# A change to a kernel

A Trainium2 kernel in raw Bass. Each change is traced through the code before it is run; then its result is given, and at the end why.

## The inputs

From the reference program:

~~~python
D_MODEL = 1024
BATCH = 1
SEQ = 1024
DEPTH = 4
DEC_BATCH = 8
DEC_SEQ = 1
PAST_LEN = 1024
PAGE_SIZE = 128
N_MIXERS = 3
N_RET = (DEPTH + 2) // 3
N_DIFF = (DEPTH + 1) // 3
N_LRU = DEPTH // 3
RET_HEADS = 4
RET_DK = 256
RET_DV = 512
RET_QK = RET_HEADS * RET_DK
RET_V = RET_HEADS * RET_DV
RET_CHUNK = 128
DIFF_HEADS = 8
DIFF_DK = 64
DIFF_DV = 2 * DIFF_DK
DIFF_QK = DIFF_HEADS * 2 * DIFF_DK
DIFF_V = DIFF_HEADS * DIFF_DV
Q_BLOCK = 128
LRU_WIDTH = 1536
LRU_BLOCKS = 12
LRU_BW = LRU_WIDTH // LRU_BLOCKS
CONV_W = 4
LRU_C = 8.0
NORM_EPS = 1e-6
kernel_name = 'hybrid_ret_diffattn_rglru_step'
~~~

The reference program's inputs, by name, type and shape:

~~~text
x_prompt: float32 [1, 1024, 1024]
x_sample: float32 [8, 1, 1024]
state_ret: float32 [2, 8, 4, 256, 512]
cache_k: float32 [1, 80, 128, 8, 128]
cache_v: float32 [1, 80, 128, 8, 128]
page_table: int32 [8, 8]
state_lru_h: float32 [1, 8, 1536]
state_lru_conv: float32 [1, 8, 3, 1536]
norm_g: float32 [4, 1024]
ret_w_in: float32 [2, 1024, 6144]
ret_w_out: float32 [2, 2048, 1024]
diff_w_in: float32 [1, 1024, 4096]
diff_q_gain: float32 [1, 64]
diff_k_gain: float32 [1, 64]
diff_lam_q1: float32 [1, 64]
diff_lam_k1: float32 [1, 64]
diff_lam_q2: float32 [1, 64]
diff_lam_k2: float32 [1, 64]
diff_sub_gain: float32 [1, 128]
diff_w_out: float32 [1, 1024, 1024]
lru_w_in: float32 [1, 1024, 3072]
lru_conv_w: float32 [1, 4, 1536]
lru_conv_b: float32 [1, 1536]
lru_wa: float32 [1, 12, 128, 128]
lru_ba: float32 [1, 1536]
lru_wx: float32 [1, 12, 128, 128]
lru_bx: float32 [1, 1536]
lru_lambda: float32 [1, 1536]
lru_w_out: float32 [1, 1536, 1024]
~~~

## The kernel

This version passes the check below. Parts that the changes do not touch are left out, as marked.

~~~python
from contextlib import ExitStack
import math
import numpy as np
import concourse.bass as bass
from concourse import mybir
P = 128
D_MODEL = 1024
SEQ = 1024
NS = 8
T = SEQ + NS
KT = D_MODEL // P
CHUNKS = [(0, 384), (384, 384), (768, 264)]
# ... lines 13 to 17 left out
RH, RDK, RDV = 4, 256, 512
# ... lines 19 to 21 left out
RET_UNITS = RH * RU_IN + RU_OUT
DH, DV = 8, 128
PAGES = 8
LAM_INIT = 0.8 - 0.6 * math.exp(-0.3 * 1)
DIFF_IN, DIFF_OUT = 32, 8
LRU_W, LRU_B = 1536, 12
LRU_IN, LRU_OUT = 24, 16
# ... lines 29 to 33 left out
AX = mybir.AxisListType
# ... lines 35 to 56 left out
        self.eng, self.sem, self.n, self.off = eng, sem, 0, 0
# ... lines 58 to 62 left out
        self.at, self.per = self.n, per
        self.off = (i - start) * per
    def done(self, rounds):
        assert self.n - self.at == self.per, (self.n - self.at, self.per)
        self.n = self.at + self.per * rounds
        self.off = 0
class Pos:
    def __init__(self, base, i=0, per=0):
        self.base, self.i, self.per = base, i, per
    def at(self, k):
        return self.base + k if self.per == 0 else self.i * self.per + (self.base + k)
    def half(self, k):
        return (self.base + k) // 2 if self.per == 0 else self.i * (self.per // 2) + (self.base + k) // 2
class Arena:
    def __init__(self, ap, size):
        self.ap, self.size, self.at = ap, size, 0
    def take(self, *shape):
        n = int(np.prod(shape))
        assert self.at + n <= self.size, f"arena: {self.at + n} of {self.size}"
        v = self.ap[:, self.at:self.at + n]
        self.at += n
        names = "abcd"[:len(shape)]
        if len(shape) > 1:
            kw = {names[i]: shape[i] for i in range(1, len(shape))}
            v = v.rearrange(f"p ({' '.join(names)}) -> p {' '.join(names)}", **kw)
        return v
UNIT_AT = [0, RET_UNITS, RET_UNITS + DIFF_IN + DIFF_OUT, RET_UNITS + DIFF_IN + DIFF_OUT + LRU_IN + LRU_OUT]
# ... lines 90 to 94 left out
def trunk(nc, A, LAYERS=4):
    ctx = ExitStack()
    with ctx:
        def sb(name, shape, dt=F32):
            return ctx.enter_context(nc.sbuf_tensor(name, shape, dt))
        def sem(name):
            return ctx.enter_context(nc.semaphore(name))
# ... lines 102 to 107 left out
        ident, ones = sb("ident", [P, P]), sb("ones", [P, P])
# ... lines 109 to 141 left out
        def hold(eng, x):
            eng.sem_inc(held[x], 1)
# ... lines 144 to 149 left out
        def split_hi(act, unit, raw, j, kt=KT):
# ... lines 151 to 153 left out
        def split_lo(pool, unit, j, kt=KT):
            pool.wait_ge(w_hi, unit.at(j) + 1)
            pool.tensor_tensor(Wl[:, j % 2, 0:kt * P], wraw[:, j % 2, 0:kt * P],
                               Wh[:, j % 2, 0:kt * P].bitcast(F32), ALU.subtract).then_inc(w_lo, 1)
            pool.wait_ge(w_lo, unit.at(j) + 1)
            pool.sem_inc(raw_free, 1)
        def unit_bank(j, c):
            return bank[(j + c) % 2]
        def unit_chunk(pe, unit, j, c, f, kt=KT, ks=None, new_h=False):
# ... lines 163 to 201 left out
        def norm_pe(pe, layer, c):
# ... lines 203 to 207 left out
            nc.tensor.matmul(NB[:, 0:w], ones[:, :], ss[:, c0:c0 + w], start=True, stop=True).then_inc(nrm_ps, 1)
# ... lines 209 to 261 left out
        def residual_dve(dve, unit, j, m, c, final, sqb, sqn):
# ... lines 263 to 266 left out
            nc.vector.tensor_tensor(x, unit_bank(j, c)[:, 0:w], x, ALU.add).then_inc(unit_ev, 1)
# ... lines 268 to 277 left out
        al = arena()
# ... lines 279 to 285 left out
        def input_sp(sp):
            sp.sem_inc(raw_free, CR)
# ... lines 288 to 338 left out
        def input_dve(dve, ch):
            nc.vector.memset(ones[:, :], 1.0).then_inc(const_ms, 1)
# ... lines 341 to 401 left out
        al = arena()
# ... lines 403 to 449 left out
        CREDITS = [(x, 1) for x in (r_tr, r_te, r_sc, r_sd, r_qd, r_o, r_st, r_su, r_sq, r_rs, r_on,
# ... lines 451 to 454 left out
        def done(n):
            return n + 2
        def ret_sp(sp, lay):
# ... lines 458 to 464 left out
            def value_rows(h, bs):
                n8, ntr = Pos(8 * RH * j_, h, 8), Pos(RTR * RH * j_, h, RTR)
                if 0 in bs:
# ... lines 468 to 470 left out
                    sp.wait_ge(r_vst, Pos(RH * j_, h, 1).at(0) * 16 + 16)
                for b in bs:
                    if b >= 4:
                        sp.wait_ge(r_sn, done(n8.at(b - 4)))
                    sp.dma_start(vbr[:, b % 4, :], v_d[b:b + 1, :].to_broadcast([P, RDV])).then_inc(r_vld[b % 4], 16)
# ... lines 476 to 629 left out
        def ret_pe(pe, lay):
            f = FILL_AT[lay]
            with pe.Fori(0, RH) as h:
                unit, raw, n1, n8, ntr = ret_places(lay, h)
                for s in range(36):
# ... lines 635 to 691 left out
                    if t == 10:
                        pe.wait_ge(r_fs, done(n1.at(0)))
                        for d in range(4):
                            last = nc.tensor.matmul(SC[:, 160:160 + NS], ones[:, :], sq_s[:, d, :], start=(d == 0),
                                                    stop=(d == 3))
                        last.then_inc(r_fin, 1)
        def ret_act(act, lay):
            j_ = lay // 3
            with act.Fori(0, RH) as h:
                unit, raw, n1, n8, ntr = ret_places(lay, h)
                n2, n4, n6 = (Pos(x * RH * j_, h, x) for x in (2, 4, 6))
                for s in range(36):
# ... lines 704 to 726 left out
                    for b in (range(4) if s == 12 else [t] if 4 <= t < NS else []):
                        act.wait_ge(r_sst[b % 4], n2.at(b // 4) * 16 + 16)
# ... lines 729 to 732 left out
                    if 0 <= t - 2 < NBLK:
                        r = t - 2
                        act.wait_ge(r_tr, done(ntr.at(18 + r)))
                        act.wait_ge(r_on_st[r % 2], n4.at(r // 2) * 16 + 16)
# ... lines 737 to 746 left out
                    if 0 <= t - 1 < NS:
                        b = t - 1
                        act.wait_ge(r_hc, n1.at(0) * 16 + 16)
                        act.wait_ge(r_sld[b % 4], n2.at(b // 4) * 16 + 16)
# ... lines 751 to 770 left out
        def ret_dve(dve, ch, lay):
            with dve.Fori(0, RH) as h:
                unit, raw, n1, n8, ntr = ret_places(lay, h)
                n2 = Pos(2 * RH * (lay // 3), h, 2)
                ch.loop(h, 0, RCH)
                for s in range(36):
# ... lines 777 to 793 left out
                    if 0 <= t - 1 < NBLK:
# ... lines 795 to 800 left out
                        else:
                            dve.wait_ge(r_su, prior(n8.at(r)))
                            nc.vector.scalar_tensor_tensor(St[:, 0, :], St[:, 0, :], gamC, SB0[:, :], ALU.mult, ALU.add)
                            nc.vector.scalar_tensor_tensor(St[:, 1, :], St[:, 1, :], gamC, SB1[:, :], ALU.mult,
                                                           ALU.add).then_inc(r_su, 1)
# ... lines 806 to 808 left out
                    if 0 <= t < NBLK:
# ... lines 810 to 813 left out
                        nc.vector.tensor_tensor(qdT[:, t % 2, :, :], qT[:, :, t * P:(t + 1) * P],
                                                qdec.rearrange("p (x n) -> p x n", x=1).to_broadcast([P, 2, P]),
                                                ALU.mult).then_inc(r_qd, 1)
                    if 0 <= t - 1 < NS:
                        b = t - 1
                        dve.wait_ge(r_vld[b % 4], n2.at(b // 4) * 16 + 16)
                        dve.wait_ge(r_sg, done(n8.at(b)))
                        for x in range(2):
                            last = nc.vector.scalar_tensor_tensor(sring[:, b % 4, x, :], vbr[:, b % 4, :],
                                                                  kT[:, x, SEQ + b:SEQ + b + 1], sring[:, b % 4, x, :],
                                                                  ALU.mult, ALU.add)
# ... lines 825 to 830 left out
                    if t == 11:
                        dve.wait_ge(r_fin, done(n1.at(0)))
                        rsqrt(dve, ch, SC[:, 160:160 + NS], 1.0 / RDV, rs_s[:, :], nt)
                        nc.vector.tensor_tensor(so[:, :, :], so[:, :, :],
                                                rs_s[:, :].rearrange("p (x n) -> p x n", x=1).to_broadcast([P, 4, NS]),
                                                ALU.mult).then_inc(r_fo, 1)
            ch.done(RH)
        def ret_pool(pool, lay):
            with pool.Fori(0, RH) as h:
                unit = Pos(UNIT_AT[lay], h, RU_IN)
                for j in range(RU_IN):
                    split_lo(pool, unit, j + 1)
        PG = PAGES * P
        TX = SEQ + P
        al = arena()
# ... lines 846 to 851 left out
        kring, vring = al.take(2, PG), al.take(2, PG)
        prod = al.take(TX)
        dgst = al.take(2, WMAX)
# ... lines 855 to 860 stand in the diff
        lamv = sc2[:, 0, 0, 0:256].rearrange("p (a d) -> p a d", a=4)
        lam2, negl = al.take(2), al.take(1)
        ptab = al.take(NS * PAGES)
        ppk = al.take(3 * NS)
        assert A["cache_k"].shape[1] <= 128 and PAGES <= 9
        rsk, rsn, ktmp = al.take(18), al.take(18), al.take(2, 18)
        stok, sbt = al.take(2, PAGES, NS), al.take(PAGES)
        pTs = al.take(9 * NS)
# ... lines 869 to 876 left out
        DTR, DOB = bank[4], bank[5]
# ... lines 878 to 880 left out
        d_tr, d_te = sem("d_tr"), sem("d_te")
        d_kn = sem("d_kn")
        d_qs = sem("d_qs")
        d_t3, d_ns, d_nr, d_nn, d_ng = (sem(x) for x in ("d_t3", "d_ns", "d_nr", "d_nn", "d_ng"))
        d_qst, d_qb = sem("d_qst"), sem("d_qb")
# ... lines 886 to 891 stand in the diff
        d_o, d_sq, d_rs, d_on = sem("d_o"), sem("d_sq"), sem("d_rs"), sem("d_on")
        d_th = sem("d_th")
        d_gst, d_ost = sems("d_gst", 2), sems("d_ost", 2)
# ... lines 895 to 901 stand in the diff
        SLABS = {5: [0], 6: [1, 2], 7: [3, 4], 8: [5], 9: [6, 7]}
# ... lines 903 to 909 stand in the diff
            for s in range(12):
                if attn:
                    out += [("V", x) for x in V_AT.get(s, [])]
                if attn and 1 <= s <= 8:
                    out += [("B", s - 1, x) for x in range((s - 1) // 4 + 1)]
                if proj:
# ... lines 916 to 922 stand in the diff
        class Round:
            def __init__(self, i, proj, attn, dyn):
                uses = diff_uses(proj, attn)
                self.i, self.proj, self.attn = i, proj, attn
                def pos(base, per):
                    return Pos(base, i, per) if dyn else Pos(base + per * i)
                self.unit = pos(UNIT_AT[1], 4)
                self.n1, self.n2, self.n3, self.n4, self.n8 = (pos(0, x) for x in (1, 2, 3, 4, 8))
                self.p1, self.p4, self.p8, self.p16 = (pos(-x, x) for x in (1, 4, 8, 16))
                self.base = Pos(DN0 - DN, i, DN) if dyn else Pos(0 if i == 0 else DN0 + (i - 1) * DN)
                self.tr = lambda *use: self.base.at(uses.index(use))
        def diff_rounds(eng, body, ch=None):
            body(Round(0, True, False, False))
            with eng.Fori(1, DH) as i:
                if ch is not None:
                    ch.loop(i, 1, DCH_PER)
                body(Round(i, True, True, True))
            if ch is not None:
                ch.done(DH - 1)
            body(Round(DH, False, True, False))
        def diff_sp(sp):
            win, wout = A["diff_w_in"][0], A["diff_w_out"][0]
            def weights(h, j):
                load_w(sp, Pos(RAW_AT[1], h, 4), j, w_block(win, 0, KT, h * P + COLS[j] * D_MODEL))
            def slab(cache, ring, ld, used, n8, h, b):
                sp.wait_ge(used, n8.at(b) + 1)
                hold(sp, "sp")
                for p in range(PAGES):
# ... lines 951 to 957 left out
            def query_rows(r):
                sp.wait_ge(d_qs, done(r.n2.at(0)))
                sp.dma_start(q_d, qtk[0:NS, SEQ:TX]).then_inc(d_qst, 16)
                sp.wait_ge(d_qst, r.n1.at(0) * 16 + 16)
                sp.dma_start(qb[:, :, :].rearrange("p b d -> p (b d)"),
                             q_d.rearrange("(a b) d -> a (b d)", a=1).to_broadcast([P, NS * P])).then_inc(d_qb, 16)
            def body(r, last_proj=False):
                i = r.i
                for what, x in (("V", 0), ("V", 1), ("K", 0), ("K", 1), ("W", 2), ("V", 2), ("W", 3), ("V", 3), ("V", 4), ("V", 5), ("V", 6), ("N", 0), ("V", 7), ("Q", 0), ("K", 2), ("K", 3), ("K", 4), ("K", 5), ("K", 6), ("N", 1), ("K", 7)):
                    if what == "V" and r.attn:
                        slab(A["cache_v"], vring, d_vld, d_vu, r.p8, i - 1, x)
                    if what == "K" and r.proj:
                        slab(A["cache_k"], kring, d_kld, d_ku, r.n8, i, x)
                    if what == "Q" and r.proj:
                        query_rows(r)
                    if what == "W" and r.proj:
                        weights(i, x)
                    if what == "N" and r.proj and not last_proj:
                        weights(i + 1, x)
                    if what == "N" and last_proj:
                        load_w(sp, Pos(RAW_AT[1] + 32), x, w_block(wout, 0, KT, x * P))
# ... lines 979 to 986 left out
            sp.dma_start(gqb, A["diff_q_gain"].to_broadcast([P, 64])).then_inc(d_ld, 16)
            sp.dma_start(gkb, A["diff_k_gain"].to_broadcast([P, 64])).then_inc(d_ld, 16)
            for x, name in enumerate(("diff_lam_q1", "diff_lam_k1", "diff_lam_q2", "diff_lam_k2")):
                sp.dma_start(lamv[:, x, :], A[name].to_broadcast([P, 64])).then_inc(d_ld, 16)
# ... lines 991 to 993 left out
            body(Round(0, True, False, False))
            with sp.Fori(1, DH - 1) as i:
                body(Round(i, True, True, True))
            body(Round(DH - 1, True, True, False), True)
            body(Round(DH, False, True, False))
            out_sp(sp, 1, wout, UNIT_AT[1] + 32, RAW_AT[1] + 32, [(4, 0)], diff_stage_wait, loaded=2,
                   after=lru_setup_sp if LAYERS > 2 else None)
        def diff_stage_wait(sp, lay):
            for x in range(2):
                sp.wait_ge(d_gst[x], 16 * DH * (2 - x) + 16)
                sp.wait_ge(d_ost[x], 16 * 4 * DH + 16)
            for x in (d_kst, d_vst, d_sst):
                sp.wait_ge(x, 16 * DH + 16)
            sp.wait_ge(d_rows, 32 * DH + 16)
            sp.wait_ge(d_sfo, done(DH - 1))
            sp.wait_ge(d_te, done(DN0 + (DH - 1) * DN + len(diff_uses(False, True)) - 1))
        def diff_pe(pe):
            def body(r):
                def bank_free(*use):
                    pe.wait_ge(d_te, prior(r.tr(*use)))
                def scores(t):
                    pe.wait_ge(d_mx, prior(r.p16.at(2 * t)))
                    W = (t + 1) * P
                    for a in range(0, W, 512):
                        e = min(W, a + 512)
                        for m in range(2):
                            last = nc.tensor.matmul(SSC[m][:, a:e], qf[64 * m:64 * m + 64, t * P:(t + 1) * P],
                                                    kf[64 * m:64 * m + 64, a:e], start=True, stop=True)
                            if e == W:
                                last.then_inc(d_sc, 1)
                def probs(tb, half):
                    bank_free("B", tb, half)
                    for y in range(min(4, tb + 1 - 4 * half)):
                        b = 4 * half + y
                        last = nc.tensor.transpose(DTR[:, y * P:(y + 1) * P], sc2[:, tb % 2, 0, b * P:(b + 1) * P],
                                                   ident[:, :])
                    last.then_inc(d_tr, 1)
                for s in range(12):
                    if r.attn and s < NBLK:
                        if s == 0:
# ... lines 1034 to 1046 stand in the diff
                        pe.wait_ge(d_pc, done(r.p8.at(s - 1)))
                        probs(s - 1, 0)
                    if r.attn and NBLK // 2 < s <= NBLK:
                        probs(s - 1, 1)
                    if r.proj:
                        unit_chunk(pe, r.unit, s // NC_, s % NC_, FILL_AT[1], ks=range(KT // 2, KT))
                        for x in T1_AT.get(s, []):
# ... lines 1054 to 1057 left out
                            for b, w in blocks_of(cs):
                                o = b * P - c0
                                last = nc.tensor.transpose(DTR[0:w, o:o + P], hraw[:, x % 2, o:o + w], ident[:, :])
                            last.then_inc(d_tr, 1)
                        if s in T2_AT:
                            x = T2_AT[s]
                            pe.wait_ge(d_kn, done(r.n2.at(x)))
                            if r.attn:
# ... lines 1066 to 1070 left out
                    if r.attn and 1 <= s <= NBLK:
                        tb = s - 1
                        pe.wait_ge(d_te, done(r.tr("B", tb, tb // 4)))
                        pe.wait_ge(d_on, prior(r.p8.at(tb)))
                        for b in range(tb + 1):
                            last = nc.tensor.matmul(DOB[:, 0:P], pT[:, tb % 2, b, :], vf[:, b, :], start=(b == 0),
                                                    stop=(b == tb))
                        last.then_inc(d_o, 1)
                    if r.attn and 2 <= s <= 9:
# ... lines 1080 to 1086 stand in the diff
                    if r.proj and s == 9:
                        pe.wait_ge(d_t2e, done(r.n2.at(1)))
                        pe.wait_ge(d_sb, done(r.n1.at(0)))
                        hold(pe, "pe")
                        for m in range(2):
                            for p in range(PAGES):
# ... lines 1093 to 1095 left out
                if r.proj:
# ... lines 1097 to 1099 left out
                    for p in range(PAGES):
                        nc.tensor.transpose(DTR[:, p * NS:(p + 1) * NS], es[0:NS, 0, p * P:(p + 1) * P],
                                            ident[0:NS, 0:NS])
                    nc.tensor.matmul(DTR[:, 64:72], ones[0:NS, :], diagw[0:NS, :], start=True, stop=True)\
                      .then_inc(d_tr, 1)
            diff_rounds(pe, body)
            out_pe(pe, 1, UNIT_AT[1] + 32, [(4, 0)], LAST == 1)
        def diff_act(act):
# ... lines 1108 to 1111 left out
            def t1_copy(r, x):
# ... lines 1113 to 1116 left out
                act.wait_ge(d_tr, done(r.tr("T1", x)))
                if x == K0:
                    act.wait_ge(d_kst, r.n1.at(0) * 16 + 16)
                    act.wait_ge(d_rows, r.n2.at(0) * 16 + 16)
                if x == V0:
                    act.wait_ge(d_vst, r.n1.at(0) * 16 + 16)
                if cs == 2:
                    rows = {0: qtk[0:NS, SEQ:TX], 1: ktk[0:NS, SEQ:TX], 3: vs8[0:NS, :]}[js]
                    act.activation(rows, DTR[0:NS, 256:384], ACT.Copy)
                if x == 11:
                    act.activation(vsf, hraw[:, 1, 256:264], ACT.Copy)
                act.activation(dst[:, c0:c0 + nb * P], DTR[:, 0:nb * P], ACT.Copy).then_inc(d_te, 1)
                if x in (2, 5):
                    act.wait_ge(d_te, done(r.tr("T1", x)))
                    act.sem_inc(d_t3, 1)
            def body(r):
# ... lines 1133 to 1138 left out
                for s in range(12):
                    j, c = divmod(s, NC_)
                    c0, w = CHUNKS[c]
                    for x in V_AT.get(s, []) if r.attn else []:
                        act.wait_ge(d_tr, done(r.tr("V", x)))
# ... lines 1144 to 1150 stand in the diff
                            act.wait_ge(d_tr, done(r.tr("B", tb, half)))
                            nb = min(4, tb + 1 - 4 * half)
                            act.activation(pT[:, tb % 2, 4 * half:4 * half + nb, :].rearrange("p b t -> p (b t)"),
                                           DTR[:, 0:nb * P], ACT.Copy).then_inc(d_te, 1)
                    if r.attn and 2 <= s <= 9:
                        act.wait_ge(d_rs, done(r.p8.at(s - 2)))
                        if s > 2:
                            act.wait_ge(d_tr, done(r.tr("D", s - 3)))
                        act.activation(donb, DOB[:, 0:P], ACT.Copy, scale=drs).then_inc(d_on, 1)
                    if r.attn and s < NBLK:
                        W = (s + 1) * P
                        act.wait_ge(d_nm, done(r.p8.at(s)))
                        for m in range(2):
                            act.activation(sc2[:, s % 2, m, 0:W], sc2[:, s % 2, m, 0:W], ACT.Exp,
                                           bias=nm2[:, s % 2, m:m + 1], accum_out=l2[:, s % 2, m:m + 1]).then_inc(d_ex, 1)
                    if r.proj:
# ... lines 1167 to 1170 left out
                        if j != 2:
                            if s == 9:
                                act.wait_ge(unit_ev, ev_val(r.unit.at(2), 2))
                            if s < 2:
                                act.wait_ge(d_tr, r.base.at(0) + 1)
                            else:
                                act.wait_ge(d_tr, done(r.tr("T1", {9: 5, 10: 5}.get(s, s - 2))))
                            act.activation(hraw[:, s % 2, 0:w], src, ACT.Copy).then_inc(unit_ev, 1)
                        else:
                            act.wait_ge(d_gst[c % 2], (r.n1.at(0) if c == 1 else r.n2.at(c // 2)) * 16 + 16)
                            act.activation(dgst[:, c % 2, 0:w], src, ACT.Tanh, scale=0.5).then_inc(d_th, 1)
                        for x in T1_AT.get(s, []):
# ... lines 1183 to 1186 left out
                        if s in T2_AT:
                            x = T2_AT[s]
                            act.wait_ge(d_t2, done(r.n2.at(x)))
                            act.activation((qf, kf)[x], SSC[x], ACT.Copy).then_inc(d_t2e, 1)
                        if s == 9:
                            act.wait_ge(d_kn, done(r.n2.at(1)))
# ... lines 1193 to 1197 left out
                    if r.attn and 1 <= s <= NBLK:
                        act.wait_ge(d_o, done(r.p8.at(s - 1)))
                        act.activation(junk, DOB[:, 0:P], ACT.Square, accum_out=dsq).then_inc(d_sq, 1)
                    if r.attn and 2 <= s <= 9:
                        tb = s - 2
                        act.wait_ge(d_tr, done(r.tr("D", tb)))
                        act.wait_ge(d_ost[tb % 2], r.p4.at(tb // 2) * 16 + 16)
                        act.activation(donst[:, tb % 2, :], DTR[:, 0:P], ACT.Copy, scale=sgf).then_inc(d_te, 1)
                        act.wait_ge(d_te, done(r.tr("D", tb)))
                        act.dma_start(on_d[bass.ds(i - 1, 1), :, tb * P:(tb + 1) * P].rearrange("a p t -> (a p) t"),
                                      donst[:, tb % 2, :]).then_inc(d_ost[tb % 2], 16)
                    if r.proj and s == 10:
                        act.wait_ge(d_snm, done(r.n1.at(0)))
                        for m in range(2):
                            act.activation(es[0:NS, m, :], SSC[m][0:NS, :], ACT.Exp, bias=snm[0:NS, m:m + 1],
                                           accum_out=sl[0:NS, m:m + 1])
                        for m in range(2):
# ... lines 1215 to 1221 stand in the diff
                if r.proj:
                    t1_copy(r, 11)
                    act.wait_ge(d_te, done(r.tr("T1", 11)))
# ... lines 1225 to 1228 left out
            diff_rounds(act, body)
            out_act(act, 1, UNIT_AT[1] + 32, RAW_AT[1] + 32, [(4, 0)], LAST == 1)
        DCH_PER = 183
        def diff_dve(dve, ch):
# ... lines 1233 to 1235 left out
            ch.link(nc.vector.tensor_copy(pk, ids[:, :, 0:PAGES:3]))
            for y in (1, 2):
                n = (PAGES - y + 2) // 3
                last = nc.vector.scalar_tensor_tensor(pk[:, :, 0:n], ids[:, :, y:PAGES:3], float(128 ** y), pk[:, :, 0:n],
                                                      ALU.mult, ALU.add)
# ... lines 1241 to 1246 left out
            nc.vector.tensor_reduce(lam2, prod[:, 0:P].rearrange("p (a d) -> p a d", a=2), AX.X, ALU.add)\
# ... lines 1248 to 1253 left out
            ch.link(nc.vector.scalar_tensor_tensor(negl, lam2[:, 1:2], -LAM_INIT, lam2[:, 0:1], ALU.add, ALU.subtract))
            dve.sem_inc(d_set, 1)
            def max_scores(r, t, m):
                W = (t + 1) * P
                dve.wait_ge(d_sc, done(r.p16.at(2 * t + m)))
                if m == 0 and t >= 2:
                    dve.wait_ge(d_tr, done(r.tr("B", t - 2, (t - 2) // 4)))
                hold(dve, "dve")
                nc.vector.tensor_tensor_reduce(
                    out=sc2[:, t % 2, m, 0:W], in0=SSC[m][:, 0:W], in1=strip[:, SEQ - W:SEQ], scale=1.0,
                    scalar=-1e30, op0=ALU.add, op1=ALU.max, accum_out=mx2[:, t % 2, m:m + 1]).then_inc(d_mx, 1)
            def combine(r, tb):
                W = (tb + 1) * P
# ... lines 1267 to 1271 left out
                nc.vector.scalar_tensor_tensor(sc2[:, tb % 2, 0, 0:W], sc2[:, tb % 2, 1, 0:W], ratio,
                                               sc2[:, tb % 2, 0, 0:W], ALU.mult, ALU.add).then_inc(d_pc, 1)
            def norm(r, x):
                dve.wait_ge(d_ns, done(r.n2.at(x)))
                nc.vector.tensor_reduce(rsk[:, 0:16], nsq[0].rearrange("p (g d) -> p g d", d=64), AX.X, ALU.add)
                nc.vector.tensor_reduce(rsk[:, 16:18], nsq[1].rearrange("p (g d) -> p g d", d=64), AX.X, ALU.add)\
                  .then_inc(d_nr, 1)
                dve.wait_ge(d_nr, done(r.n2.at(x)))
                dve.wait_ge(d_kn, prior(r.n2.at(x)))
                rsqrt(dve, ch, rsk, 1.0 / 64, rsn, ktmp, d_nn)
            def body(r):
                if r.attn:
                    ch.link(nc.vector.tensor_scalar(strip, strip, 0.5, None, ALU.mult))
                if r.proj:
                    ch.link(nc.vector.tensor_scalar(sbt, sbt, 0.5, None, ALU.mult))
                for s in range(12):
                    if r.attn and s < NBLK:
                        max_scores(r, s, 0)
                    if r.attn and 1 <= s <= EARLY:
                        combine(r, s - 1)
                    if r.attn and 2 <= s <= 9:
                        tb = s - 2
                        dve.wait_ge(d_sq, done(r.p8.at(tb)))
                        d0 = rl0[:, tb % 2:tb % 2 + 1]
                        ch.link(nc.vector.scalar_tensor_tensor(dx, dsq, d0, d0, ALU.mult, ALU.mult))
                        dve.wait_ge(d_on, prior(r.p8.at(tb)))
                        rsqrt(dve, ch, dx, 1.0 / DV, drs, rnt)
                        nc.vector.tensor_tensor(drs, drs, d0, ALU.mult).then_inc(d_rs, 1)
                    if r.attn and s < NBLK:
                        max_scores(r, s, 1)
# ... lines 1302 to 1308 stand in the diff
                        nc.vector.tensor_tensor(osq2, osm, osm, ALU.mult).then_inc(d_ssq, 1)
                    if r.proj:
                        if 6 <= s <= 8:
                            c = s - 6
                            w = CHUNKS[c][1]
                            dve.wait_ge(d_th, done(r.n3.at(c)))
                            dve.wait_ge(unit_ev, ev_val(r.unit.at(2), c) - 1)
                            nc.vector.scalar_tensor_tensor(dgst[:, c % 2, 0:w], dgst[:, c % 2, 0:w], 1.0,
                                                           unit_bank(2, c)[:, 0:w], ALU.add, ALU.mult)\
# ... lines 1318 to 1323 stand in the diff
                            ch.link(nc.vector.tensor_tensor(prod[0:NS, 0:P], qtk[0:NS, SEQ:TX], ktk[0:NS, SEQ:TX],
                                                            ALU.mult))
                            ch.link(nc.vector.tensor_reduce(sself[0:NS, :],
                                                            prod[0:NS, 0:P].rearrange("p (g d) -> p g d", d=64),
                                                            AX.X, ALU.add))
                        for b in SLABS.get(s, []):
                            if b == 0:
                                dve.wait_ge(d_qb, r.n1.at(0) * 16 + 16)
                            dve.wait_ge(d_kld[b % 2], (r.n4.at(b // 2) * PAGES) * 16 + 16 * PAGES)
                            ch.link(nc.vector.tensor_tensor(
                                prod[:, 0:PG].rearrange("p (g d) -> p g d", g=PAGES),
                                kring[:, b % 2, :].rearrange("p (g d) -> p g d", g=PAGES),
                                qb[:, b, :].rearrange("p (a d) -> p a d", a=1)
                                .to_broadcast([P, PAGES, P]), ALU.mult))
                            nc.vector.tensor_reduce(stok[:, :, :, b].rearrange("p m g -> p g m"),
                                                    prod[:, 0:PG].rearrange("p (g m d) -> p g m d", g=PAGES, m=2),
                                                    AX.X, ALU.add).then_inc(d_ku, 1)
                            dve.wait_ge(d_ku, r.n8.at(b) + 3)
                        if s in NORM_AT:
                            norm(r, NORM_AT.index(s))
                        if s == 9:
                            for m in range(2):
                                last = nc.vector.tensor_tensor(stok[:, m, :, :], stok[:, m, :, :],
                                                               sbt.rearrange("p (g a) -> p g a", a=1)
                                                               .to_broadcast([P, PAGES, NS]), ALU.add)
                            last.then_inc(d_sb, 1)
                    if r.proj and s == 10:
                        dve.wait_ge(d_st, done(r.n1.at(0)))
                        nc.vector.tensor_reduce(smx[0:NS, 0:1], SSC[0][0:NS, :], AX.X, ALU.max)
                        ch.link(nc.vector.tensor_reduce(smx[0:NS, 1:2], SSC[1][0:NS, :], AX.X, ALU.max))
# ... lines 1354 to 1356 left out
                        ch.link(nc.vector.tensor_tensor(sl[0:NS, :], sl[0:NS, :], sef[0:NS, :], ALU.add))
# ... lines 1358 to 1360 left out
                        ch.link(nc.vector.tensor_scalar(wself[0:NS, :], sef[0:NS, 1:2], sl[0:NS, 1:2], None, ALU.mult))
                        ch.link(nc.vector.scalar_tensor_tensor(wself[0:NS, :], sef[0:NS, 0:1], sl[0:NS, 0:1],
                                                               wself[0:NS, :], ALU.mult, ALU.add))
# ... lines 1364 to 1370 stand in the diff
                        rsqrt(dve, ch, fsum, 1.0 / DV, ors, ont)
                        nc.vector.scalar_tensor_tensor(osm, osm, sgf, ors, ALU.mult, ALU.mult).then_inc(d_sfo, 1)
                if r.proj:
                    dve.wait_ge(d_tr, done(r.tr("P")))
                    nc.vector.tensor_copy(pTs, DTR[:, 0:72]).then_inc(d_te, 1)
                    dve.wait_ge(d_te, done(r.tr("P")))
# ... lines 1377 to 1387 stand in the diff
                        pool.wait_ge(d_nr, prior(n2.at(j)))
                        pool.tensor_tensor(nsq[1], v[:, SEQ:TX], v[:, SEQ:TX], ALU.mult)
                        pool.tensor_tensor(nsq[0], v[:, 0:SEQ], v[:, 0:SEQ], ALU.mult).then_inc(d_ns, 1)
                        pool.wait_ge(d_nn, done(n2.at(j)))
                        for x, (ga_, ge) in enumerate(((16, 18), (0, 16))):
                            part = g3[:, ga_:ge, :]
                            pool.tensor_tensor(part, part, rsn[:, ga_:ge].rearrange("p (g a) -> p g a", a=1)
                                               .to_broadcast([P, ge - ga_, 64]), ALU.mult).then_inc(d_ng, 1)
# ... lines 1396 to 1401 stand in the diff
        OH, OC, OHS, OCS = 0, 1, 4, 12
        al = arena()
        xpad = al.take(3 + SEQ)
        xcv, gtr, gti, ga, gm, hb, lg, pb = (al.take(T) for _ in range(8))
        al.at = LRU_STAGE + 2 * KT * WMAX
# ... lines 1407 to 1423 left out
        CREDITS += [(x, 1) for x in (l_xc, l_tg, l_at, l_m, l_sq, l_h, l_th, l_pr)] + [(l_gt, 12)]
        CREDITS += [(x, 16) for x in (l_hst,)]
        LU, LF = UNIT_AT[2], FILL_AT[2]
        def lru_at(n):
            return (Pos(LU, n, 2), Pos(0, n, 1), Pos(0, n, 2), Pos(0, n, 3), Pos(0, n, 6))
# ... lines 1429 to 1435 left out
        def lru_setup_sp(sp):
            rows = 0
            for name in ("state_lru_conv", "state_lru_h", "lru_conv_w", "lru_conv_b", "lru_ba", "lru_bx", "lru_lambda"):
                src = {"state_lru_conv": lambda a: a[0].rearrange("b r w -> (b r) w"),
                       "state_lru_h": lambda a: a[0], "lru_conv_w": lambda a: a[0]}.get(name, lambda a: a)(A[name])
# ... lines 1441 to 1444 left out
        def lru_sp(sp):
            win, wout = A["lru_w_in"][0], A["lru_w_out"][0]
            def weights(n):
                for j in range(2):
                    load_w(sp, Pos(LU, n, 2), j, w_block(win, 0, KT, n * P + j * LRU_W))
# ... lines 1450 to 1457 left out
            with sp.Fori(0, LRU_B // 2 - 1) as i:
# ... lines 1459 to 1468 left out
        def lru_pe(pe):
# ... lines 1470 to 1474 left out
            def block(n, slot, pair):
                unit, n1, n2, n3, n6 = lru_at(n)
# ... lines 1477 to 1488 left out
            with pe.Fori(0, LRU_B // 2) as i:
# ... lines 1490 to 1498 left out
        def lru_act(act):
            act.wait_ge(l_z, 1)
            act.activation(sp_[1], sp_[1], ACT.Exp).then_inc(l_z, 1)
            def block(n):
                unit, n1, n2, n3, n6 = lru_at(n)
# ... lines 1504 to 1534 left out
            with act.Fori(0, LRU_B) as n:
# ... lines 1536 to 1551 left out
        def lru_dve(dve, ch):
# ... lines 1553 to 1560 left out
            ch.link(nc.vector.tensor_scalar(s, z, 2.0, None, ALU.add))
# ... lines 1562 to 1565 left out
            for k in range(17, 2, -2):
                ch.link(nc.vector.scalar_tensor_tensor(p, p, 1.0 / k, q, ALU.add, ALU.mult))
            ch.link(nc.vector.scalar_tensor_tensor(p, p, 1.0, s, ALU.add, ALU.mult))
            ch.link(nc.vector.tensor_scalar(neg, neg, 0.0, 0.5, ALU.max, ALU.mult))
            ch.link(nc.vector.tensor_tensor(p, p, neg, ALU.add))
# ... lines 1571 to 1573 left out
            dve.sem_inc(l_set, 1)
            def block(n):
                unit, n1, n2, n3, n6 = lru_at(n)
# ... lines 1577 to 1584 left out
                for k in range(4):
                    tap = lp[:, LW + k:LW + k + 1]
                    src_s = cs[:, :, k] if k < 3 else xs8
                    if k == 0:
                        nc.vector.tensor_scalar(xcv[:, SEQ:T], src_s, tap, lp[:, LB:LB + 1], ALU.mult, ALU.add)
                        ins = nc.vector.tensor_scalar(xcv[:, 0:SEQ], xpad[:, 0:SEQ], tap, lp[:, LB:LB + 1], ALU.mult,
                                                      ALU.add)
                    else:
                        nc.vector.scalar_tensor_tensor(xcv[:, SEQ:T], src_s, tap, xcv[:, SEQ:T], ALU.mult, ALU.add)
                        ins = nc.vector.scalar_tensor_tensor(xcv[:, 0:SEQ], xpad[:, k:k + SEQ], tap, xcv[:, 0:SEQ],
                                                             ALU.mult, ALU.add)
# ... lines 1596 to 1598 left out
                def g_mul(c):
# ... lines 1600 to 1602 left out
                    nc.vector.scalar_tensor_tensor(lg[:, c0:c0 + w], lg[:, c0:c0 + w], 1.0,
                                                   unit_bank(1, c)[:, 0:w], ALU.add, ALU.mult).then_inc(unit_ev, 1)
# ... lines 1605 to 1608 left out
                nc.vector.scalar_tensor_tensor(gm, gm, 1.0, gtr, ALU.add, ALU.mult).then_inc(l_m, 1)
# ... lines 1610 to 1626 left out
            dve.sem_inc(l_oev, 1)
# ... lines 1628 to 1642 left out
        def _(sp):
            for x, n in CREDITS:
                sp.sem_inc(x, n)
            sp.sem_inc(unit_ps, CR_PS)
            sp.sem_inc(unit_ev, CR)
# ... lines 1648 to 1723 left out
~~~

## The check

Each version is built for the chip and then run in the instruction-level simulator with its race detector on. The run must end, and the outputs must be finite and agree with the reference within bounds. A version can fail by a data race, a semaphore race, a deadlock, NaN or inf, wrong values, a read of memory that it has not written, or a refusal by the build. The simulator fills memory that was never written with NaN and refuses most reads of bytes that still belong to an earlier tile.

## Change 1, to the kernel above

~~~diff
--- before.py
+++ after.py
@@ -855,6 +855,7 @@
         donst = al.take(2, P)
         donb, junk = al.take(P), al.take(P)
         vs8 = al.take(P)
+        vsum = al.take(2, P)
         qb = al.take(NS, P)
         gqb, gkb = al.take(64), al.take(64)
         sgf = al.take(1)
@@ -886,6 +887,7 @@
         d_t2, d_t2e = sem("d_t2"), sem("d_t2e")
         d_kld, d_vld = sems("d_kld", 2), sems("d_vld", 2)
         d_ku, d_vu = sem("d_ku"), sem("d_vu")
+        d_vw = sem("d_vw")
         d_sb, d_st, d_snm, d_sex, d_spc = sem("d_sb"), sem("d_st"), sem("d_snm"), sem("d_sex"), sem("d_spc")
         d_ssq, d_sfo = sem("d_ssq"), sem("d_sfo")
         d_sc, d_mx, d_nm, d_ex, d_pc = sem("d_sc"), sem("d_mx"), sem("d_nm"), sem("d_ex"), sem("d_pc")
@@ -895,7 +897,7 @@
         d_kst, d_vst, d_sst, d_rows = sem("d_kst"), sem("d_vst"), sem("d_sst"), sem("d_rows")
         CREDITS += [(x, 1) for x in (d_qs, d_t3, d_ns, d_nr, d_nn, d_ng, d_tr, d_te, d_kn, d_t2, d_t2e, d_sb, d_st, d_snm, d_sex, d_spc, d_ssq, d_sfo,
                                      d_sc, d_mx, d_nm, d_ex, d_pc, d_o, d_sq, d_rs, d_on, d_th)]
-        CREDITS += [(x, 2) for x in (d_ku, d_vu)]
+        CREDITS += [(x, 2) for x in (d_ku, d_vu)] + [(d_vw, 1)]
         CREDITS += [(x, 16) for x in (*d_gst, *d_ost, d_kst, d_vst, d_sst, d_rows)]
         Q0, K0, G0, V0 = 0, 3, 6, 9
         COLS = (0, 1, 3, 2)
@@ -903,7 +905,9 @@
         T1_AT = {1: [0], 2: [1], 3: [2], 4: [3], 5: [4], 6: [5], 10: [9], 11: [10, 11]}
         EARLY = 5
         NORM_AT = (4, 7)
-        V_AT = {0: [0], 1: [1], 2: [2], 3: [3], 4: [4], 5: [5], 6: [6], 7: [7]}
+        V_AT = {3: [0, 1], 5: [2, 3], 7: [4, 5], 9: [6, 7]}
+        VSUM_AT = {2: [0, 1], 4: [2, 3], 6: [4, 5], 8: [6, 7]}
+        VW_AT = ((0, 1, 2, 3), (4, 5), (6, 7))
         T2_AT = {8: 0, 9: 1}
         def diff_uses(proj, attn):
             out = []
@@ -916,7 +920,7 @@
                     out += [("T1", x) for x in T1_AT.get(s, [])]
                 if attn and 2 <= s <= 9:
                     out.append(("D", s - 2))
-                if attn and s == 9:
+                if attn and s == 10:
                     out.append(("F",))
             return out + [("P",)] * proj
         DN0, DN = len(diff_uses(True, False)), len(diff_uses(True, True))
@@ -1034,13 +1038,10 @@
                             pe.wait_ge(d_te, r.base.at(0) + 1)
                         scores(s)
                     for x in V_AT.get(s, []) if r.attn else []:
-                        pe.wait_ge(d_vld[x % 2], (r.p4.at(x // 2) * PAGES) * 16 + 16 * PAGES)
+                        pe.wait_ge(d_vu, r.p8.at(x) + 3)
                         bank_free("V", x)
-                        for p in range(PAGES):
-                            last = nc.tensor.matmul(DTR[:, 0:1], vring[:, x % 2, p * P:(p + 1) * P],
-                                                    pTs[:, p * NS + x:p * NS + x + 1], start=(p == 0),
-                                                    stop=(p == PAGES - 1))
-                        last.then_inc(d_tr, 1)
+                        nc.tensor.matmul(DTR[:, 0:1], vsum[:, x % 2, :], ones[:, 0:1], start=True, stop=True)\
+                          .then_inc(d_tr, 1)
                     if r.proj:
                         unit_chunk(pe, r.unit, s // NC_, s % NC_, FILL_AT[1], ks=range(0, KT // 2))
                     if r.attn and 1 <= s <= NBLK:
@@ -1080,7 +1081,7 @@
                         pe.wait_ge(d_on, done(r.p8.at(s - 2)))
                         bank_free("D", s - 2)
                         nc.tensor.transpose(DTR[:, 0:P], donb, ident[:, :]).then_inc(d_tr, 1)
-                    if r.attn and s == 9:
+                    if r.attn and s == 10:
                         pe.wait_ge(d_ssq, done(r.p1.at(0)))
                         bank_free("F")
                         nc.tensor.matmul(DTR[:, 0:NS], ones[:, :], osq2, start=True, stop=True).then_inc(d_tr, 1)
@@ -1144,7 +1145,6 @@
                         if x == 0:
                             act.wait_ge(d_sst, r.p1.at(0) * 16 + 16)
                         act.activation(osm[:, x:x + 1], DTR[:, 0:1], ACT.Copy).then_inc(d_te, 1)
-                        act.sem_inc(d_vu, 1)
                     if r.attn and 1 <= s <= NBLK:
                         tb = s - 1
                         for half in range(tb // 4 + 1):
@@ -1215,7 +1215,7 @@
                             last = act.activation(sef[0:NS, m:m + 1], sself[0:NS, m:m + 1], ACT.Exp,
                                                   bias=snm[0:NS, m:m + 1])
                         last.then_inc(d_sex, 1)
-                    if r.attn and s == 10:
+                    if r.attn and s == 11:
                         act.wait_ge(d_sfo, done(r.p1.at(0)))
                         act.dma_start(on_d[bass.ds(i - 1, 1), :, SEQ:T].rearrange("a p t -> (a p) t"), osm)\
                            .then_inc(d_sst, 16)
@@ -1302,7 +1302,7 @@
                         dve.wait_ge(d_mx, done(r.p16.at(2 * s + 1)))
                         nc.vector.tensor_scalar(nm2[:, s % 2, :], mx2[:, s % 2, :], -1.0, None, ALU.mult)\
                           .then_inc(d_nm, 1)
-                    if r.attn and s == 8:
+                    if r.attn and s == 9:
                         dve.wait_ge(d_te, done(r.tr("V", 7)))
                         ch.link(nc.vector.tensor_tensor(vsf, vsf, pTs[:, 64:72], ALU.mult))
                         ch.link(nc.vector.tensor_tensor(osm, osm, vsf, ALU.add))
@@ -1318,6 +1318,11 @@
                               .then_inc(unit_ev, 1)
                     if r.attn and EARLY <= s < NBLK:
                         combine(r, s)
+                    for x in VSUM_AT.get(s, []) if r.attn else []:
+                        dve.wait_ge(d_vw, done(r.p8.at(x)))
+                        dve.wait_ge(d_tr, done(r.tr("V", x - 2)) if x >= 2 else r.base.at(0) + 1)
+                        nc.vector.tensor_reduce(vsum[:, x % 2, :], vring[:, x % 2, :].rearrange("p (g d) -> p d g", d=P),
+                                                AX.X, ALU.add).then_inc(d_vu, 1)
                     if r.proj:
                         if s == 8:
                             dve.wait_ge(d_kn, done(r.n2.at(1)))
@@ -1364,7 +1369,7 @@
                         nc.vector.tensor_scalar(diagw[0:NS, :], ident[0:NS, 0:NS], wself[0:NS, :], None, ALU.mult)
                         nc.vector.scalar_tensor_tensor(es[0:NS, 0, :], es[0:NS, 0, :], sl[0:NS, 0:1], es[0:NS, 1, :],
                                                        ALU.mult, ALU.add).then_inc(d_spc, 1)
-                    if r.attn and s == 9:
+                    if r.attn and s == 10:
                         dve.wait_ge(d_tr, done(r.tr("F")))
                         nc.vector.tensor_copy(fsum, DTR[:, 0:NS]).then_inc(d_te, 1)
                         dve.wait_ge(d_te, done(r.tr("F")))
@@ -1377,11 +1382,20 @@
             diff_rounds(dve, body, ch)
             out_dve(dve, ch, 1, UNIT_AT[1] + 32, [(4, 0)], LAST == 1, 0.5)
         def diff_pool(pool):
-            with pool.Fori(0, DH) as h:
-                unit, n2, n4 = Pos(UNIT_AT[1], h, 4), Pos(0, h, 2), Pos(0, h, 4)
+            def weigh(r, x):
+                pool.wait_ge(d_te, r.base.at(0) + 1)
+                pool.wait_ge(d_vld[x % 2], (r.p4.at(x // 2) * PAGES) * 16 + 16 * PAGES)
+                v3 = vring[:, x % 2, :].rearrange("p (g d) -> p g d", d=P)
+                pool.tensor_tensor(v3, v3, pTs[:, x:x + (PAGES - 1) * NS + 1:NS].rearrange("p (g a) -> p g a", a=1)
+                                   .to_broadcast([P, PAGES, P]), ALU.mult).then_inc(d_vw, 1)
+            def body(r):
+                unit, n2, n4 = r.unit, r.n2, r.n4
                 for j in range(4):
-                    split_lo(pool, unit, j + 1)
-                    if j in (0, 1):
+                    if r.proj:
+                        split_lo(pool, unit, j + 1)
+                    for x in VW_AT[j] if r.attn and j < 3 else ():
+                        weigh(r, x)
+                    if r.proj and j in (0, 1):
                         v, gain = ((qtk, gqb), (ktk, gkb))[j]
                         g3 = v.rearrange("p (g d) -> p g d", d=64)
                         pool.wait_ge(d_t3, done(n2.at(j)))
@@ -1396,6 +1410,7 @@
                             pool.wait_ge(d_ng, done(n4.at(2 * j + x)))
                             pool.tensor_tensor(part, part, gain.rearrange("p (a d) -> p a d", a=1)
                                                .to_broadcast([P, ge - ga_, 64]), ALU.mult).then_inc((d_qs, d_kn)[x], 1)
+            diff_rounds(pool, body)
             out_pool(pool, 1, UNIT_AT[1] + 32, [(4, 0)], LAST == 1)
         LC0, LH0, LW, LB, LBA, LBX, LY, LNY = 0, 24, 32, 36, 37, 38, 39, 40
         NPAR, NOUT = 40, 36
~~~

### Trace

1. Hunks in order.
- `vsum = al.take(2, P)`: a new two-slot SBUF buffer, 256 fp32 (1 KiB) per partition.
- `d_vw = sem("d_vw")`: a new semaphore; `CREDITS` gives it 1, and `d_vu` keeps 2.
- `V_AT` becomes `{3: [0, 1], 5: [2, 3], 7: [4, 5], 9: [6, 7]}`. `VSUM_AT` (steps 2, 4, 6, 8) and `VW_AT` are new.
- `F` moves from step 9 to 10 in `diff_uses`, PE and DVE. The `osm` store moves from 10 to 11, and the `vsf`/`osm` block from 8 to 9.
- PE: eight page matmuls become one, `vsum[:, x % 2, :]` against `ones[:, 0:1]` into `DTR[:, 0:1]` (bank 4).
- ACT: `act.sem_inc(d_vu, 1)` is removed.
- DVE: a page-sum `tensor_reduce` from `vring` to `vsum` increments `d_vu`.
- Pool: `weigh` multiplies `vring` in place by `pTs` and increments `d_vw`. The loop becomes `diff_rounds(pool, body)`.

2. Operands of the new instructions. `pTs[:, x:x + 57:8]` has 8 elements (x, x+8, …, x+56), and for x = 7 the last is 63, inside the 72. It matches the old index `p * NS + x`. The Pool operands `v3` and `pTs` are both SBUF, so the ban on Pool touching PSUM does not apply. The reduce reads `p d g`, with g stepping 128 elements inside one partition, and writes 128 values. The matmul has K = 128, M = 128, N = 1. `ones` is set by `input_dve` at the start. No illegal operand shows. The arena total has hidden terms, so no sum can be formed.

3. Counting `d_vu` and `d_vw`. In round i, `r.p8.at(x)` is 8(i-1)+x. After reduce x, `d_vu` is 2 + 8(i-1)+x+1, and PE waits for `r.p8.at(x) + 3`, the same value. After weigh x, `d_vw` is 1 + 8(i-1)+x+1, which is `done(r.p8.at(x))`. Both semaphores have one incrementing engine apart from the opening credit. The counts agree.

4. Are the bytes of `vring` ordered? The load raises `d_vld[x % 2]`, Pool waits for its full 8 × 16 for that slab, DVE waits for `d_vw`, and the next load of the slot waits in `slab` with `sp.wait_ge(used, n8.at(b) + 1)`. For b = 2 in round 1 that is 3, the value after reduce 0. DMA, Pool, DVE and DMA form a chain.

5. Is `vsum` overwritten while PE reads it? Slot x % 2 is rewritten after `d_tr` reaches `done(r.tr("V", x - 2))`. For x = 0, 1 the wait is `r.base.at(0) + 1`, every transposition use of earlier rounds. That covers V 6 and V 7 of the previous round. `pTs` is read after `d_te` reaches `r.base.at(0) + 1`, and the previous round's last use is `("P",)`, the copy that writes `pTs`. The copy of this round's P follows the DVE reduce 7, hence weigh 7. Closed by these two waits.

6. `F`: `diff_uses` lists V, B, T1, D, F within a step, and the PE code in step 10 issues T1 before F, with the same move on DVE. The `osm` block at step 9 waits for `done(r.tr("V", 7))`, PE's step 9, early in the step; `d_ssq` then feeds PE at 10. The matched moves keep the order.

7. Pool order in round 1: split 1, weigh 0, 1, 2, 3, norm Q, split 2, weigh 4, 5, norm K, split 3, weigh 6, 7, split 4. Does weigh 2, 3 before norm Q stall? Slab 2 needs reduce 0 and slab 3 needs reduce 1, both at DVE step 2. Slab 3 also stands behind W3 on SP, whose raw buffer is released by split 1, already first on Pool. DVE step 4 has reduces 2 and 3 before `norm(r, 0)`, and Pool has weigh 2, 3 before that norm. This part proceeds.

8. The release points have moved to DVE, so SP's order must be run. SP's list in a full round ends V2, W3, V3, V4, V5, V6, N0, V7, Q0, K2, …, and each entry is executed in sequence with its wait.
- V4 in round 1: `d_vu` ≥ 5, three reduces (0 to 2), DVE step 4.
- V5: ≥ 6, reduces 0 to 3, DVE step 4.
- V6: ≥ 7, five reduces, so reduce 4, DVE step 6.
- V7: ≥ 8, six reduces, so reduce 5, DVE step 6.
Q0 (`query_rows`) follows both V6 and V7 on the SP stream.

9. Does DVE need Q0 before step 6? `SLABS = {5: [0], ...}`. At step 5, with `r.proj` true, `if b == 0: dve.wait_ge(d_qb, r.n1.at(0) * 16 + 16)`. In round 1 that is 32. `d_qb` is raised 16 per round by the second DMA of `query_rows`. Could a credit cover it? The 16-credit line for this layer lists `*d_gst, *d_ost, d_kst, d_vst, d_sst, d_rows`, without `d_qb`. Round 0 supplies 16, so DVE needs round 1's own Q0.

10. The cycle in round 1: DVE step 5 waits for `d_qb` ≥ 32. SP issues that DMA only after passing V6, which waits for `d_vu` ≥ 7. The fifth reduce in the round is x = 4 at `VSUM_AT[6]`, later on the DVE stream than the step-5 wait. `d_vu` stands at 2 + 4 = 6. No other engine increments it, since ACT's increment is gone. DVE and SP wait for each other.

11. Why did the old text escape? `V_AT` had V 4 and V 5 at steps 4 and 5, and ACT released each slot after copying its result. V6 and V7 could therefore load, and Q0 follow, without DVE passing its step-5 slab. The removed hunk took that path away.

12. Could something stop the run sooner? Round 0 has `attn` false: no weigh, no reduce, no V slab, and SP reaches Q0 directly. In round 1 up to step 5 the new accesses are ordered by steps 4 and 5. The hidden lines may hold more waits, but none can let DVE skip its in-order wait or let SP skip V6.

13. Forecast: the certain fault is a wait cycle between DVE step 5 and SP's V6 in the first round with attention, on every schedule. Arena space is the one thing left unsettled ahead of it. The run is expected to hang.

Verdict before the run: it deadlocks (chance of passing: 3 in 100).

### Result

The version deadlocked.

~~~text
DeadlockException: Deadlock detected!
simulate(): machine quiescent with 29 timeline(s) still parked — deadlock:
  Core 0: DVE waits for SP, SP waits for DVE.
  The program has branches, so an instruction said to be still to come may never run.
  Core 0: DVE is stuck at I-24194 (FusedRegOps, just before kernel.py:1338): d_qb (Sem182) is 16 and must be >= 32. SP I-2022 (DMACopy, kernel.py:966) would add 16, but comes 72 instructions after I-1820, where SP is stuck; 1 more instruction would add to it.
  Core 0: SP is stuck at I-1820 (EventSemaphore, just before kernel.py:956): d_vu (Sem190) is 6 and must be >= 7. DVE I-19336 (TensorReduce, kernel.py:1324) adds 1 on each pass of its loop, and DVE is stuck in that loop at I-24194; 15 more instructions would add to it.
  Core 0: PL is stuck at I-22878 (EventSemaphore, just before kernel.py:14
~~~

## Trying a fix

Steps 8 to 10 already found this. DVE is stuck on `d_qb`, 16 against 32, at slab 0; SP, which would add 16, is stuck at V6's wait on `d_vu`, 6 against 7. A repair must put Q0 ahead of V6. The message is cut at PL.

~~~diff
--- before.py
+++ after.py
@@ -968,5 +968,5 @@
             def body(r, last_proj=False):
                 i = r.i
-                for what, x in (("V", 0), ("V", 1), ("K", 0), ("K", 1), ("W", 2), ("V", 2), ("W", 3), ("V", 3), ("V", 4), ("V", 5), ("V", 6), ("N", 0), ("V", 7), ("Q", 0), ("K", 2), ("K", 3), ("K", 4), ("K", 5), ("K", 6), ("N", 1), ("K", 7)):
+                for what, x in (("V", 0), ("V", 1), ("K", 0), ("K", 1), ("W", 2), ("V", 2), ("W", 3), ("V", 3), ("V", 4), ("V", 5), ("Q", 0), ("V", 6), ("N", 0), ("V", 7), ("K", 2), ("K", 3), ("K", 4), ("K", 5), ("K", 6), ("N", 1), ("K", 7)):
                     if what == "V" and r.attn:
                         slab(A["cache_v"], vring, d_vld, d_vu, r.p8, i - 1, x)
~~~

V4 and V5 need only reduces 2 and 3, and Q0 needs norm Q, all fed by DVE step 4, so `d_qb` reaches 32 before slab 0. V6 and V7 then follow reduces 4 and 5, which precede slab 2 within step 6. `query_rows` keeps its own waits and no count changes. The remaining risk is a hidden wait, or a race over arena bytes shifted by `vsum`, that the hang concealed. Chance of passing: 77 in 100.

The patched version passed the check.

The run bears out the cause and shows neither the hidden wait nor the race named as a remaining risk; the patched version was not run on a chip. Moving one list entry cures the cycle, since `d_qb` no longer depends on V6. It gives up a freedom: V6, N0 and V7 are now issued only behind the waits of `query_rows`, in round 0 too for N0. The statement above that a repair must put Q0 ahead of V6 is too strong: this cycle would also be broken if reduces 4 and 5 both stood before slab 0 on DVE's stream (not run).

## Why change 1 failed

The rule comes from the code: each stream executes its waits in order, so two streams hang when each awaited increment lies behind the other's wait. Before the change, ACT's release of a slot kept SP's list clear of DVE's slab wait. The Trainium skill's page "Debugging Trainium Hangs" names unsatisfiable semaphore waits as a cause, so a chip would hang too (not run).

The trace in hindsight. The forecast was right, and step 10 decided it with the values of steps 8 and 9. The result bears out step 9's finding that no credit covers `d_qb`, and it settles step 13's doubt about arena space, since the program was built and simulated. The patched version, which differs only in the list order, agrees with steps 3 to 7 finding no further fault in the simulator. Step 7 took the release of the raw buffer from `split_lo` while `load_w` is left out, but the verdict did not rest on it.

To carry over. When the release of a ring slot moves to another engine, run the loader's whole in-order list against that engine's stream: any load the engine awaits must not stand behind a slot whose release comes later on the same engine.
